# A change to a kernel

A Trainium2 kernel in Tile for eight cores. Each change is traced through the code before it is run; then its result is given, and at the end why.

## The inputs

From the reference program:

~~~python
D_MODEL = 1024
BATCH = 1
SEQ = 1024
DEPTH = 1
HEAD_DIM = 64
N_HEADS_NA = 8
N_HEADS_DIL = 8
N_HEADS = N_HEADS_NA + N_HEADS_DIL
D_NA = N_HEADS_NA * HEAD_DIM
D_DIL = N_HEADS_DIL * HEAD_DIM
D_MIX = D_NA + D_DIL
D_FF = 2816
GRID_W = 64
NA_KH = 8
NA_KW = 16
NA_COL_BLOCK = 16
NA_COL_SPAN = 32
DIL_PATTERNS = ((128, 1), (512, 4), (2048, 16))
DIL_QBLOCK = 128
T5_BUCKETS = 32
T5_MAX_DIST = 1024
NORM_EPS = 1e-6
MASK_VALUE = -1e30
kernel_name = 'hybrid_na_dilated_macaron_layer'
_drawn_inputs = setup_float32
def setup_float32(seed: int = 0) -> dict:
    key = jax.random.key(0)
    ks = jax.random.split(key, 20)
    def nrm(k, shape, scale):
        return jax.random.normal(k, shape, jnp.float32) * scale
    def gain(k, shape):
        return 1.0 + 0.05 * jax.random.normal(k, shape, jnp.float32)
    return {
        'x': nrm(ks[0], (BATCH, SEQ, D_MODEL), 1.0),
        'ffn1_pre_g': gain(ks[1], (DEPTH, D_MODEL)),
        'ffn1_w_gate': nrm(ks[2], (DEPTH, D_MODEL, D_FF), D_MODEL ** -0.5),
        'ffn1_w_up': nrm(ks[3], (DEPTH, D_MODEL, D_FF), D_MODEL ** -0.5),
        'ffn1_w_down': nrm(ks[4], (DEPTH, D_FF, D_MODEL), D_FF ** -0.5),
        'ffn1_post_g': gain(ks[5], (DEPTH, D_MODEL)),
        'mix_pre_g': gain(ks[6], (DEPTH, D_MODEL)),
        'w_qkv': nrm(ks[7], (DEPTH, D_MODEL, 3 * D_MIX), D_MODEL ** -0.5),
        'na_rel_bias': nrm(ks[8], (DEPTH, N_HEADS_NA, 2 * NA_KH - 1, 2 * NA_KW - 1), 0.5),
        't5_rel_bias': nrm(ks[9], (N_HEADS_DIL, T5_BUCKETS), 0.5),
        'na_out_g': gain(ks[10], (DEPTH, D_NA)),
        'dil_out_g': gain(ks[11], (DEPTH, D_DIL)),
        'w_out': nrm(ks[12], (DEPTH, D_MIX, D_MODEL), D_MIX ** -0.5),
        'mix_post_g': gain(ks[13], (DEPTH, D_MODEL)),
        'ffn2_pre_g': gain(ks[14], (DEPTH, D_MODEL)),
        'ffn2_w_gate': nrm(ks[15], (DEPTH, D_MODEL, D_FF), D_MODEL ** -0.5),
        'ffn2_w_up': nrm(ks[16], (DEPTH, D_MODEL, D_FF), D_MODEL ** -0.5),
        'ffn2_w_down': nrm(ks[17], (DEPTH, D_FF, D_MODEL), D_FF ** -0.5),
        'ffn2_post_g': gain(ks[18], (DEPTH, D_MODEL)),
    }
def setup_float32(seed=0):
    import zlib
    import numpy as np
    out = dict(_drawn_inputs(seed))
    spreads = {}
    factors = {'ffn2_post_g': 3.675}
    for name, (base, spread) in spreads.items():
        noise = np.random.default_rng([zlib.crc32(name.encode()), seed]).standard_normal(out[name].shape)
        drawn = base * np.exp(spread * noise) if base else spread * noise
        out[name] = jnp.asarray(drawn.astype(out[name].dtype))
    for name, factor in factors.items():
        out[name] = (out[name] * factor).astype(out[name].dtype)
    return out
def setup_inputs():
    return {k: jnp.asarray(v).astype(jnp.bfloat16) for k, v in setup_float32(0).items()}
~~~

## The kernel

This version passes the check below.

~~~python
import math
import numpy as np
import ml_dtypes
import concourse.bass as bass
from concourse import mybir
from concourse.libnrt import PhysicalAddress, get_dma_mask_from_physical, logical_to_physical_core_id
BF = mybir.dt.bfloat16
F32 = mybir.dt.float32
ALU = mybir.AluOpType
AF = mybir.ActivationFunctionType
AX = mybir.AxisListType
GRP = [list(range(8))]
NF = 11
EPS = 1e-6
NEG = -1e30
WCH = [2, 3, 3, 3]
WD2 = [4, 4, 3]
ALL3 = ("core_a", "core_b", "hbm")
K0 = (0, 8, 24, 32)
DELTA = (0, -8, -8, -16)
ZLEN = 1088
def input_shard_spec():
    return {
        "ffn1_w_gate": (None, None, "hbm"),
        "ffn1_w_up": (None, None, "hbm"),
        "ffn1_w_down": (None, "hbm", None),
        "ffn2_w_gate": (None, None, "hbm"),
        "ffn2_w_up": (None, None, "hbm"),
        "ffn2_w_down": (None, "hbm", None),
        "na_rel_bias": (None, ALL3, None, None),
        "t5_rel_bias": (ALL3, None),
    }
def _bucket(rel):
    n = abs(rel)
    if n < 8:
        b = n
    else:
        b = min(8 + int(np.float32(np.log(np.float32(n) / np.float32(8))) / np.float32(math.log(128)) * np.float32(8)), 15)
    return (16 if rel > 0 else 0) + b
def _bf(a):
    return np.ascontiguousarray(a).astype(ml_dtypes.bfloat16)
def _consts():
    c = {}
    c["ident"] = np.eye(128, dtype=np.float32)
    oh = np.zeros((33, ZLEN), np.float32)
    for u in range(383):
        off = u - 191
        oh[_bucket(off) if abs(off) <= 64 else 32, u] = 1
    for u in range(191):
        off = u - 95
        oh[_bucket(off * 4) if abs(off) <= 64 else 32, 383 + u] = 1
    for u in range(511):
        d = u - 255
        oh[_bucket(d * 4) if d % 4 == 0 else 32, 574 + u] = 1
    oh[32, 1085:] = 1
    c["oh"] = oh
    mk = np.zeros((128, 34), np.float32)
    for p in range(128):
        cb, i, cc = p // 32, p // 16 % 2, p % 16
        st = min(max(16 * cb + cc - 8, 0), 48)
        kc = K0[cb] + np.arange(32)
        mk[127 - p, :32][(kc < st) | (kc >= st + 16)] = NEG
        mk[127 - p, 32 if i else 33] = NEG
    c = {k: _bf(v) for k, v in c.items()}
    c["maskf"] = mk
    return c
SYNC = mybir.DependencyInfo(mybir.DependencyClass.Sync, mybir.DependencyReason.DATA)
G_F1PRE, G_MIXPRE, G_OUT, G_F2PRE, G_F1POST, G_MIXPOST = 0, 8, 16, 24, 32, 40
def kernel(tc, ins, outs):
    nc = tc.nc
    with tc.sbuf_pool(name="sb", bufs=1) as pool, \
            tc.tile_pool(name="dram", bufs=1, space=bass.MemoryType.DRAM) as dpool, \
            tc.psum_pool(name="ps", bufs=1, reuse_waits="tile") as psum:
        with tc.manual_schedule():
            Kernel(tc, nc, pool, dpool, psum, ins, outs).run()
class Post:
    def __init__(self, k, ps, rcv, xb, xres, gp, gn, mul, xob, xo, h):
        self.k, self.ps, self.rcv, self.xb, self.xres, self.gp, self.gn, self.mul, self.xob, self.xo, self.h = \
            k, ps, rcv, xb, xres, gp, gn, mul, xob, xo, h
    def gain(self, c):
        return self.k.gcol[:, c:c + 8].unsqueeze(2).broadcast_to([128, 8, 64])
    def row(self, r):
        return r[:].unsqueeze(1).broadcast_to([128, 8, 64])
    def tile(self, name):
        return self.k.sb([128, 8, 64], BF, name, bufs=2)
    def square(self, ap):
        self.sq = self.tile("psq")
        self.k.nc.scalar.activation(self.sq[:], ap, AF.Square)
    def s1(self):
        self.s1a()
        self.s1b()
    def s1a(self):
        nc = self.k.nc
        y = self.ps
        if self.rcv is not None:
            yt = self.tile("py")
            nc.vector.tensor_tensor(yt[:], self.ps, self.rcv, op=ALU.add)
            y = yt[:]
        self.square(y)
        self.y = y
    def s1b(self):
        self.yg = self.tile("pyg")
        self.k.nc.vector.tensor_tensor(self.yg[:], self.y, self.gain(self.gp), op=ALU.mult)
    def mm(self, ps):
        k, nc = self.k, self.k.nc
        for c in range(8):
            nc.tensor.matmul(ps, lhsT=k.C["ones"][:], rhs=self.sq[:, c, :], start=(c == 0), stop=(c == 7),
                             skip_group_check=True)
        self.s = ps
    def pow(self, mul):
        k, nc = self.k, self.k.nc
        v = k.sb([128, 64], F32, "pv", bufs=2)
        nc.scalar.activation(v[:], self.s, AF.Ln, scale=mul / 1024, bias=k.eps[:, 0:1] if mul == 1.0 else k.eps[:, 1:2])
        r = k.sb([128, 64], BF, "prr", bufs=2)
        nc.scalar.activation(r[:], v[:], AF.Exp, scale=-0.5)
        return r
    def s2(self):
        nc = self.k.nc
        r = self.pow(1.0 / self.mul)
        self.t = self.tile("pt")
        nc.vector.tensor_tensor(self.t[:], self.yg[:], self.row(r), op=ALU.mult)
        nc.vector.tensor_tensor(self.xob, self.t[:], self.xb, op=ALU.add)
        self.square(self.xob)
        self.xg = self.tile("pxg")
        nc.vector.tensor_tensor(self.xg[:], self.xob, self.gain(self.gn), op=ALU.mult)
    def s3(self):
        r = self.pow(1.0)
        self.k.nc.vector.tensor_tensor(self.h, self.xg[:], self.row(r), op=ALU.mult)
    def s4(self):
        self.k.nc.vector.tensor_tensor(self.xo, self.t[:], self.xres, op=ALU.add)
class Kernel:
    def __init__(self, tc, nc, pool, dpool, psum, ins, outs):
        self.tc, self.nc, self.pool, self.dpool, self.psum = tc, nc, pool, dpool, psum
        self.ins, self.outs = ins, outs
        self.chain, self.skews = [], []
        self.turn, self.turn2, self.nrot = 0, 0, 4
    def sb(self, shape, dt, name, bufs=1, tag=None):
        return self.pool.tile(shape, dt, name=name, tag=tag or name, bufs=bufs)
    def bk(self, bank, shape, dt, name):
        return self.psum.tile(shape, dt, name=name, offset=2048 * bank, bufs=1)
    def b1(self, shape, dt, name):
        self.turn += 1
        return self.bk(self.turn % self.nrot, shape, dt, name)
    def b2(self, shape, dt, name):
        self.turn2 += 1
        return self.bk(4 + 2 * (self.turn2 % 2), shape, dt, name)
    def fill(self, n, bank, cols=512):
        t = self.bk(bank, [128, 512], F32, "fill")
        for _ in range(n):
            self.mm(t[:, 0:cols], self.zero[:], self.zero[:].unsqueeze(1).broadcast_to([128, cols // 128, 128]), True)
    def mm(self, out, lhsT, rhs, start=False, stop=True):
        self.nc.tensor.matmul(out, lhsT=lhsT, rhs=rhs, start=start, stop=stop, skip_group_check=True)
    def load(self, out, in_, depth=3, after=None):
        h = self.nc.sync.dma_start(out=out, in_=in_)
        if len(self.chain) >= depth:
            self.tc.add_manual_dep(h.ins, self.chain[-depth].ins.name, SYNC, reason="load depth")
        if after is not None:
            self.tc.add_manual_dep(h.ins, after.ins.name, SYNC, reason="load behind a send")
        self.chain.append(h)
    def run(self):
        self.setup()
        self.load_ffn1()
        self.load_mix()
        self.pre1()
        self.ffn1()
        self.attention()
        self.outproj()
        self.ffn2()
    def const(self, k, eng, tag=None, bufs=1):
        v = self.consts[k]
        d = self.nc.inline_tensor(v, "const_" + k)
        t = self.sb(list(v.shape), F32 if k[-1] == "f" else BF, "c_" + k, tag=tag, bufs=bufs)
        eng.dma_start(out=t[:], in_=d[:, :])
        self.C[k] = t
    def setup(self):
        nc, ins = self.nc, self.ins
        x = ins["x"]
        self.consts, self.C = _consts(), {}
        pid = nc.sync.partition_id()
        self.x2b = self.sb([128, 2, 1024], BF, "x2b")
        nc.sync.dma_start(out=self.x2b[:, 0, :], in_=x[0, bass.ds(pid * 128, 128), :])
        nc.sync.dma_start(out=self.x2b[:, 1, :], in_=x[0, bass.ds(((pid & 6) + (1 - (pid & 1))) * 128, 128), :])
        self.const("ident", nc.scalar)
        self.rows1 = self.sb([8, 128], BF, "grows1")
        nc.scalar.dma_start(out=self.rows1[:], in_=ins["ffn1_pre_g"][0].rearrange("(a b) -> a b", b=128))
        nc.scalar.preload_act_table_set("natural_log_exp_and_others")
        self.gcol = self.sb([128, 48], F32, "gcol")
        self.zero = self.sb([128, 128], BF, "zero")
        nc.vector.memset(self.zero[:], 0.0)
        self.fill(12, 7)
        self.mhalf = self.sb([128, 64], F32, "mhalf")
        nc.gpsimd.memset(self.mhalf[:], -0.5)
        self.eps = self.sb([128, 2], F32, "eps")
        nc.gpsimd.memset(self.eps[:, 0:1], EPS)
        nc.gpsimd.memset(self.eps[:, 1:2], 4 * EPS)
    def setup_late(self):
        nc, ins = self.nc, self.ins
        g = nc.gpsimd
        t5 = self.sb([33, 1], BF, "t5c")
        g.memset(t5[32:33, :], NEG)
        g.dma_start(out=t5[0:32, :], in_=ins["t5_rel_bias"][0].rearrange("(a b) -> a b", b=1))
        self.const("oh", g, tag="oT")
        rrow = self.sb([1, 512], BF, "rrow")
        g.memset(rrow[:], 0.0)
        g.dma_start(out=rrow[:, 16:481], in_=ins["na_rel_bias"][0].rearrange("h a b -> h (a b)"))
        self.t5, self.rrow = t5, rrow
        self.const("maskf", g)
        self.rows = rows = self.sb([40, 128], BF, "grows")
        at = 0
        for n, k in (("mix_pre_g", 8), ("na_out_g", 4), ("dil_out_g", 4), ("ffn2_pre_g", 8),
                     ("ffn1_post_g", 8), ("mix_post_g", 8)):
            g.dma_start(out=rows[at:at + k, :], in_=ins[n][0].rearrange("(a b) -> a b", b=128))
            at += k
    def perms(self):
        nc, I = self.nc, self.C["ident"]
        for n, dt in (("ones", BF), ("pna", BF), ("pdil", BF), ("flip", BF), ("flipd", BF), ("identf", F32), ("pairf", F32)):
            self.C[n] = self.sb([128, 128], dt, "c_" + n)
        C = self.C
        cp = nc.vector.tensor_copy
        nc.vector.memset(C["ones"][:], 1.0)
        for i in range(2):
            cp(C["pna"][:].rearrange("k (i cb cc) -> k i cb cc", i=2, cb=4)[:, i],
               I[:].rearrange("k (cb i cc) -> k i cb cc", i=2, cb=4)[:, i])
        cp(C["pdil"][:].rearrange("k (pos g) -> k g pos", g=4), I[:].rearrange("k (g pos) -> k g pos", g=4))
        cp(C["flip"][:], I[:, ::-1])
        cp(C["flipd"][:].rearrange("k (g pos) -> k g pos", g=4), C["flip"][:].rearrange("k (pos g) -> k g pos", g=4))
        cp(C["identf"][:], I[:])
        for h in range(2):
            nc.vector.tensor_tensor(C["pairf"][:, 64 * h:64 * h + 64], I[:, 0:64], I[:, 64:128], op=ALU.add)
    def wtile(self, i, key, j, k):
        return self.sb([128, 8, k * 128], BF, "w%s%d_%d" % (key, i, j), tag="w%s%d" % (key, j))
    def load_gu(self, i, chunks, after=None):
        W = self.W.setdefault(i, {"g": [], "u": [], "d": []})
        for j in chunks:
            k, at = WCH[j], sum(WCH[:j])
            for key, n in (("g", "gate"), ("u", "up")):
                t = self.wtile(i, key, j, k)
                src = self.ins["ffn%d_w_%s" % (i, n)][0, :, at * 128:(at + k) * 128]
                self.load(t[:], src.rearrange("(c p) f -> p c f", p=128), after=after)
                after = None
                W[key].append(t)
    def load_d(self, i, chunks, tags, after=None):
        at = 0
        for j, k in enumerate(chunks):
            t = self.sb([128, k, 1024], BF, "wd%d_%d" % (i, j), tag=tags[j])
            self.load(t[:], self.ins["ffn%d_w_down" % i][0, at * 128:(at + k) * 128, :].rearrange("(c p) f -> p c f", p=128),
                      after=after)
            after = None
            self.W[i]["d"].append(t)
            at += k
    def load_ffn1(self):
        self.W = {}
        self.load_gu(1, range(4))
        self.load_d(1, WCH, ["wd%d" % j for j in range(4)])
    def load_mix(self):
        self.wqkv = {}
        src = self.ins["w_qkv"][0].rearrange("(c p) f -> p c f", p=128)
        for n in range(2):
            for t in range(3):
                w = self.sb([128, 8, 512], BF, "wq%d%d" % (n, t))
                for h in range(4):
                    a, c = t * 1024 + n * 512, slice(2 * h, 2 * h + 2)
                    self.load(w[:, c, :], src[:, c, a:a + 512], depth=4)
                self.wqkv[n, t] = w
        self.wout = self.sb([128, 8, 1024], BF, "wout")
        for h in range(2):
            self.load(self.wout[:, 4 * h:4 * h + 4, :],
                      self.ins["w_out"][0, 512 * h:512 * h + 512].rearrange("(c p) f -> p c f", p=128))
    def rstd(self, ss, n, mul, w=1):
        nc = self.nc
        v = self.sb([128, w], F32, "v%d" % w, bufs=2)
        nc.vector.tensor_scalar(v[:], ss, mul / n, mul * EPS, op0=ALU.mult, op1=ALU.add)
        r = self.sb([128, w], F32, "r%d" % w, bufs=2)
        nc.gpsimd.tensor_tensor(r[:], v[:], self.mhalf[:, 0:w], op=ALU.pow)
        return r
    def gains(self, rows, at):
        n = rows.shape[0]
        gp = self.b1([128, n], BF, "gp")
        self.nc.tensor.transpose(gp[:], rows[:], self.C["ident"][0:n, 0:n])
        self.nc.vector.tensor_copy(self.gcol[:, at:at + n], gp[:])
    def pre1(self):
        nc = self.nc
        g = self.gcol
        self.xn = self.sb([128, 8, 4, 64], BF, "xn")
        xs, r = [], []
        ss = self.sb([128, 2], F32, "ss1")
        junk = [self.sb([128, 1024], BF, "junk%d" % t, tag=("oT", "on")[t]) for t in range(2)]
        nc.scalar.activation(junk[0][:], self.x2b[:, 0, :], AF.Square, accum_out=ss[:, 0:1])
        nc.vector.scalar_tensor_tensor(junk[1][:], self.x2b[:, 1, :], 1.0, self.x2b[:, 1, :], op0=ALU.mult, op1=ALU.mult,
                                       accum_out=ss[:, 1:2])
        for t in range(2):
            v = self.sb([128, 2], F32, "v1", bufs=2)
            nc.scalar.activation(v[:, 0:1], ss[:, t:t + 1], AF.Ln, scale=1.0 / 1024, bias=self.eps[:, 0:1])
            nc.scalar.activation(v[:, 1:2], v[:, 0:1], AF.Exp, scale=-0.5)
            xs.append(self.sb([128, 1024], BF, "xs", bufs=2))
            nc.vector.tensor_scalar(xs[t][:], self.x2b[:, t, :], v[:, 1:2], None, op0=ALU.mult)
        self.gains(self.rows1, G_F1PRE)
        self.fill(5, 7)
        self.setup_late()
        for t in range(2):
            ps = self.b1([128, 8, 128], BF, "tps")
            for c in range(8):
                nc.tensor.transpose(ps[:, c, :], xs[t][:, c * 128:(c + 1) * 128], self.C["ident"][:])
            pv = ps[:].rearrange("p c (b k) -> p c b k", b=2)
            dst = self.xn[:, :, 2 * t:2 * t + 2]
            self.fill(2 - t, 7)
            nc.vector.tensor_tensor(dst[:, 0:5], pv[:, 0:5],
                                    g[:, 0:5].unsqueeze(2).unsqueeze(3).broadcast_to([128, 5, 2, 64]), op=ALU.mult)
            for c in range(5, 8):
                nc.scalar.activation(dst[:, c], pv[:, c], AF.Copy, scale=g[:, c:c + 1])
        nc.scalar.preload_act_table(AF.Silu)
    def residual(self):
        nc = self.nc
        self.gains(self.rows, G_MIXPRE)
        ps = self.b2([128, 8, 128], BF, "xps")
        for c in range(8):
            nc.tensor.transpose(ps[:, c, :], self.x2b[:, 0, c * 128:(c + 1) * 128], self.C["ident"][:])
        nc.vector.tensor_copy(self.xT[:].rearrange("p b c k -> p c b k"), ps[:].rearrange("p c (b k) -> p c b k", b=2))
    def pair_send(self, cc, dst, src, sem):
        for arm in self.tc.SwitchCoreId([mybir.EngineType.Pool], n=128):
            pd = logical_to_physical_core_id(arm.logical ^ 1, arm.node_id_4, trn_type="TRN2")
            pa = PhysicalAddress.from_phys(pd)
            m = get_dma_mask_from_physical(int(arm) % 128, pd)
            h = cc.remote_dma(dst, src, remote_sem=sem, pid=pa.pnc, routing_id=pa.rid, dma_engine_mask=m)
        cc.wait_inc(sem, bin(m).count("1"), acquire=[dst])
        return h
    def a2a(self, cc, pairs, sem):
        inc = 0
        for d, s in pairs:
            inc += cc.remote_dma_broadcast_einops(d, s, remote_sem=sem, rearrange="R p S f -> S p R f")
        cc.wait_inc(sem, inc, acquire=[d for d, _ in pairs])
        return cc.last_trigger
    def pair_block(self, outs):
        return self.tc.collective(replica_groups=GRP, shared_outs=outs, sems=2, alternate_barrier_sems=True)
    def act_mul(self, ps, hT, f):
        nc = self.nc
        sg = self.sb([128, 256], F32, "sg", bufs=2)
        nc.scalar.activation(sg[:], ps[:, 0, :], AF.Silu)
        nc.vector.tensor_tensor(hT[:, f, :], ps[:, 1, :], sg[:], op=ALU.mult)
    def gu_mm(self, ps, W, f, rhs, cols, first):
        j, k = [(j, k) for j, n in enumerate(WCH) for k in range(n)][f]
        for t, key in enumerate("gu"):
            for c in range(8):
                self.mm(ps[:, t, cols], W[key][j][:, c, k * 128:(k + 1) * 128], rhs(c),
                        first and t == 0 and c == 0, c == 7)
    def gate_up(self, i, xn, hooks={}, hT=None, f0=0):
        if hT is None:
            hT = self.sb([128, NF, 256], BF, "hT")
        for f in range(f0, NF):
            if f in hooks:
                hooks[f]()
            ps = self.b1([128, 2, 256], F32, "gu")
            self.gu_mm(ps, self.W[i], f, (lambda c: xn[:, c]) if i == 1 else (lambda c: xn[:, :, c, :]), slice(0, 256), True)
            self.act_mul(ps, hT, f)
        return hT
    def down_T(self, ps, hT, col, hooks={}):
        for f in range(NF):
            j, k = [(j, k) for j, n in enumerate(WCH) for k in range(n)][f]
            w = self.W[1]["d"][j]
            if f in hooks:
                hooks[f]()
            for c in range(8):
                self.mm(ps[:, c, :], w[:, k, c * 128:(c + 1) * 128], hT[:, f, col:col + 64],
                        f == 0 and c == 0, f == NF - 1)
    def down_L(self, ps, hT, col):
        for f in range(NF):
            j, k = [(j, k) for j, n in enumerate(WD2) for k in range(n)][f]
            w = self.W[2]["d"][j]
            for h in range(2):
                self.mm(ps[64 * h:64 * h + 64, :], hT[:, f, col:col + 64], w[:, k, h * 512:(h + 1) * 512],
                        f == 0, f == NF - 1)
    def evac2(self, dst, src):
        self.nc.vector.tensor_copy(dst[:, 0:256], src[:, 0:256])
        self.nc.scalar.copy(dst[:, 256:512], src[:, 256:512])
    def ffn1(self):
        self.xT = self.sb([128, 2, 8, 64], BF, "xT")
        snd = self.sb([128, 2, 512], BF, "ysnd")
        rcv = self.sb([128, 2, 512], BF, "yrcv")
        self.x1 = self.sb([128, 2, 8, 64], F32, "x1")
        self.x1b = self.sb([128, 2, 8, 64], BF, "x1b")
        h = self.sb([128, 2, 8, 64], BF, "h1")
        P = [Post(self, None, rcv[:, a].rearrange("p (c k) -> p c k", c=8), self.xT[:, a], self.xT[:, a],
                  G_F1POST, G_MIXPRE, 0.25, self.x1b[:, a], self.x1[:, a], h[:, a]) for a in range(2)]
        def part(a, hooks={}):
            ps = self.bk(4 + 2 * a, [128, 8, 64], F32, "D%d" % a)
            self.down_T(ps, hT, 128 + 64 * a, hooks)
            self.nc.vector.tensor_copy(snd[:, a], ps[:].rearrange("p c k -> p (c k)"))
            self.pair_send(cc, rcv[:, a], snd[:, a], cc.sems[a])
        def own(a, hooks={}):
            ps = self.bk(5 + 2 * a, [128, 8, 64], F32, "E%d" % a)
            P[a].ps = ps[:]
            self.down_T(ps, hT, 64 * a, hooks)
        def mid1():
            P[0].mm(sps[:, 0])
            P[0].s2()
        def mid2():
            P[0].mm(sps[:, 1])
            P[0].s3()
        with self.pair_block([rcv[:, 0], rcv[:, 1]]) as cc:
            hT = self.gate_up(1, self.xn, {1: self.bias_z, 2: self.bias_store, 3: self.perms, 4: self.residual, **{f: self.bias_skew for f in range(5, 10)}})
            self.nc.scalar.preload_act_table_set("natural_log_exp_and_others")
            part(0)
            own(0)
            sps = self.bk(4, [128, 2, 64], F32, "sps")
            P[0].s1()
            part(1)
            own(1, {1: mid1, 10: mid2})
            self.bias_sum()
        P[1].s1()
        P[0].s4()
        sps2 = self.bk(5, [128, 2, 64], F32, "sps2")
        def mid(step):
            if step == 3:
                P[1].mm(sps2[:, 0])
                P[1].s2()
            if step == 5:
                P[1].mm(sps2[:, 1])
                P[1].s3()
                P[1].s4()
        self.qkv(h, mid)
    def bias_z(self):
        nc, C, t5 = self.nc, self.C, self.t5
        zps = self.b2([1, 1024], F32, "zps")
        zps2 = self.b2([1, 64], F32, "zps2")
        for a in (0, 512):
            nc.tensor.matmul(zps[:, a:a + 512], lhsT=t5[:], rhs=C["oh"][:, a:a + 512], start=True, stop=True)
        nc.tensor.matmul(zps2[:], lhsT=t5[:], rhs=C["oh"][:, 1024:], start=True, stop=True)
        self.zrow = self.sb([1, ZLEN], BF, "zrow", tag="on")
        nc.vector.tensor_copy(self.zrow[:, 0:1024], zps[:])
        nc.vector.tensor_copy(self.zrow[:, 1024:], zps2[:])
    def bias_store(self):
        zd = self.dpool.tile([1, ZLEN], BF, name="zd")
        self.nc.gpsimd.dma_start(out=zd[:], in_=self.zrow[:])
        rd = self.dpool.tile([1, 512], BF, name="rd")
        self.nc.gpsimd.dma_start(out=rd[:], in_=self.rrow[:])
        self.zt, self.rt = zd[:].tensor, rd[:].tensor
    def bias_skew(self):
        if not self.skews:
            zt = self.zt
            bt1 = self.sb([128, 3, 256], BF, "bt1")
            bt23 = self.sb([128, 672], BF, "bt23")
            raw = self.raw = self.sb([128, 436], BF, "raw", tag="pxg", bufs=2)
            for dst, k, n in ((0, 192, 64), (64, 0, 64), (128, 64, 128)):
                self.skews.append((bt1[:, 0, dst:dst + n], bass.AP(zt, k, [[1, 128], [1, n]])))
            for q in range(4):
                self.skews.append((bt23[32 * q:32 * q + 32, 0:671], bass.AP(zt, 383, [[1, 32], [1, 671]])))
            for cb in range(4):
                for i in range(2):
                    src = bass.AP(self.rt, 16 + DELTA[cb] + 31 * i, [[1, 16], [1, 435]])
                    q = 96 - 32 * cb + 16 * i
                    self.skews.append((raw[q:q + 16, 0:435], src))
            self.bt1, self.bt2, self.bt3 = bt1, bt23[:, 0:160], bt23[:, 191:671]
        for _ in range(3):
            dst, src = self.skews.pop(0)
            self.nc.gpsimd.dma_start(out=dst, in_=src)
    def bias_sum(self):
        g, C, raw, bt1 = self.nc.gpsimd, self.C, self.raw, self.bt1
        for v, hole in ((1, 64), (2, 0)):
            g.tensor_copy(bt1[:, v, :], bt1[:, 0, :])
            g.memset(bt1[:, v, hole:hole + 64], NEG)
        self.nte = self.sb([128, 14, 32], BF, "nte")
        self.nti = self.sb([128, 9, 32], BF, "nti")
        m = C["maskf"]
        r0 = raw[:, 0:434].rearrange("p (a b) -> p a b", b=31)
        r1 = raw[:, 1:435].rearrange("p (a b) -> p a b", b=31)[:, :, 30:31]
        g.tensor_tensor(self.nte[:, :, 0:31], r0, m[:, 0:31].unsqueeze(1).broadcast_to([128, 14, 31]), op=ALU.add)
        g.tensor_tensor(self.nte[:, :, 31:32], r1, m[:, 31:32].unsqueeze(1).broadcast_to([128, 14, 1]), op=ALU.add)
        g.tensor_copy(self.nti[:, 1:8], self.nte[:, 3:10])
        for j in (0, 8):
            a = 32 + j // 8
            g.tensor_scalar(self.nti[:, j], self.nte[:, 2 + j], m[:, a:a + 1], None, op0=ALU.add)
    def qkv(self, h, mid):
        nc = self.nc
        snd = self.sb([128, 3, 8, 128], BF, "qsnd", tag="wd2")
        t1 = self.sb([128, 3, 8, 128], BF, "qk1", tag="wd1")
        t2 = self.sb([128, 3, 8, 128], BF, "qk2", tag="wd3")
        self.qz, self.kz = [t1[:, 0], t1[:, 1]], [t1[:, 2], t2[:, 0]]
        self.vT, self.osnd = t2[:, 1], t2[:, 2].rearrange("p a (n e) -> p n a e", n=2)
        for z in (self.qz, self.kz):
            nc.gpsimd.memset(z[0][64:128], 0.0)
            nc.gpsimd.memset(z[1][0:64], 0.0)
        parts = [slice(0, 64), slice(64, 128)]
        def block(a, n):
            for t in range(3):
                if a == 0:
                    mid(3 * n + t)
                ps = self.b1([128, 4, 64], F32, "qkvps")
                for j in range(4):
                    for c in range(8):
                        self.mm(ps[:, j, :], self.wqkv[n, t][:, c, j * 128:(j + 1) * 128], h[:, a, c, :],
                                j == 0 and c == 0, c == 7)
                for par in range(2):
                    src = ps[parts[par]]
                    dst = snd[parts[n], t].rearrange("p (j e) k -> p e j k", e=2)[:, par]
                    if t == 0 and n == 0:
                        src = src.rearrange("p j (cb cc) -> p j cb cc", cb=4)
                        dst = dst.rearrange("p j (cb i cc) -> p i j cb cc", cb=4, i=2)[:, a]
                    elif t == 0:
                        src = src.rearrange("p j (pos g) -> p j g pos", g=4)
                        dst = dst.rearrange("p j (g b pos) -> p b j g pos", g=4, b=2)[:, a]
                    else:
                        dst = dst[:, :, 64 * a:64 * a + 64]
                    sc = 0.125 if t == 0 else 1.0
                    if par == 0:
                        nc.vector.tensor_scalar(dst, src, sc, None, op0=ALU.mult)
                    else:
                        nc.scalar.activation(dst, src, AF.Copy, scale=sc)
        P = parts
        outs = [z[n][P[n]] for n in range(2) for z in (self.qz, self.kz)] + [self.vT[P[0]], self.vT[P[1]]]
        with self.tc.collective(replica_groups=GRP, shared_outs=outs, sems=2) as cc:
            for a in range(2):
                for n in range(2):
                    block(a, n)
                    if a == 1:
                        pairs = [(z[n][P[n]], snd[P[n], t]) for t, z in ((0, self.qz), (1, self.kz))]
                        pairs.append((self.vT[P[n]], snd[P[n], 2]))
                        tr = self.a2a(cc, pairs, cc.sems[n])
        self.after_qkv = tr
    def v_na_layout(self):
        nc, C = self.nc, self.C
        self.v_na = self.sb([128, 8, 4, 64], BF, "v_na")
        lo = C["ident"][0:64, 0:64]
        vr = self.vT[0:64].rearrange("p a (i c) -> p (a i) c", i=2)
        nc.gpsimd.memset(self.v_na[64:128, 7], 0.0)
        for r0 in range(0, 8, 2):
            ps = self.b1([128, 2, 4, 64], F32, "vps")
            for b in range(2):
                for cb in range(4):
                    for j in range(4):
                        row = 2 * (r0 + b) + j
                        if row < 16:
                            self.mm(ps[32 * j:32 * j + 32, b, cb, :], vr[:, row, K0[cb]:K0[cb] + 32], lo, b == 0 and cb == 0)
            if r0 < 6:
                if r0 % 4:
                    nc.vector.tensor_copy(self.v_na[:, r0:r0 + 2], ps[:])
                else:
                    nc.scalar.copy(self.v_na[:, r0:r0 + 2], ps[:])
            else:
                nc.vector.tensor_copy(self.v_na[:, 6], ps[:, 0])
                nc.vector.tensor_copy(self.v_na[0:64, 7], ps[0:64, 1])
    def v_dil_layout(self):
        nc, C = self.nc, self.C
        v = self.sb([128, 3, 8, 64], BF, "vall", tag="wd0")
        self.v_c, self.v_mix, self.v_cls = v[:, 0], v[:, 1], v[:, 2]
        hi = C["ident"][64:128, 64:128]
        vg = self.vT[64:128].rearrange("p a k -> p (a k)").rearrange("p (y g) -> p y g", g=4)
        ps = self.b1([128, 8, 64], F32, "vps")
        for t in range(8):
            self.mm(ps[:, t, :], self.vT[64:128, t, :], hi, t == 0)
        nc.vector.tensor_copy(self.v_c, ps[:])
        nc.gpsimd.memset(self.v_mix[64:128, 0, :], 0.0)
        nc.gpsimd.memset(self.v_mix[0:64, 7, :], 0.0)
        nc.gpsimd.tensor_copy(self.v_mix[0:64, 0:7, :], self.v_c[0:64, 1:8, :])
        nc.gpsimd.tensor_copy(self.v_mix[64:128, 1:8, :], self.v_c[64:128, 0:7, :])
        ps = self.b1([128, 8, 64], F32, "vps")
        for b in range(2):
            for g in range(4):
                self.mm(ps[:, 4 * b + g, :], vg[:, b * 128:(b + 1) * 128, g], hi, b == 0 and g == 0)
        nc.scalar.copy(self.v_cls, ps[:])
    def softmax(self, S, P, L, n):
        nc = self.nc
        nm = self.sb([128, 1], F32, "nm", bufs=4)
        den = self.sb([128, 1], F32, "den", bufs=4)
        nc.vector.reduce_max(nm[:], S, axis=AX.X, negate=True)
        nc.scalar.activation(P, S, AF.Exp, bias=nm[:], accum_out=den[:])
        return den
    def inverse(self, den):
        rd = self.sb([128, 1], F32, "rd", bufs=4)
        self.nc.vector.reciprocal(rd[:], den[:])
        return rd
    def na_scores(self, T):
        nc, C = self.nc, self.C
        q = self.qz[0][:, T, :]
        kr = self.kz[0].rearrange("p a (i c) -> p (a i) c", i=2)
        s = min(max(2 * T - 4, 0), 8)
        n = 9 if 2 <= T <= 5 else 8
        N = self.b2([128, 512], F32, "N")
        a = s - 2 * T + 6
        bias = self.nti[:] if n == 9 else self.nte[:, a:a + 8, :]
        self.mm(N[:, 0:n * 32], C["flip"][:], bias.rearrange("p a b -> p (a b)"), True)
        for cb in range(4):
            self.mm(N[32 * cb:32 * cb + 32, 0:n * 32], q[:, 32 * cb:32 * cb + 32], kr[:, s:s + n, K0[cb]:K0[cb] + 32])
        P = self.sb([128, 384], BF, "PN", bufs=2)
        if n == 9:
            nc.gpsimd.memset(P[:, 288:384], 0.0)
        rd = self.softmax(N[:, 0:n * 32], P[:, 0:n * 32], n * 32, 0)
        return P, rd, n, s
    def na_flip(self, T, P, rd, n, s):
        nc = self.nc
        nb = 3 if n == 9 else 2
        PT = self.b1([128, 3, 128], BF, "PT")
        for i in range(nb):
            nc.tensor.transpose(PT[:, i, :], P[:, i * 128:(i + 1) * 128], self.C["ident"][:])
        PS = self.sb([128, 3, 128], BF, "PSn", bufs=2)
        nc.vector.tensor_copy(PS[:, 0:nb], PT[:, 0:nb])
        return T, PS, self.inverse(rd), nb, s
    def na_values(self, T, PS, rd, nb, s):
        nc = self.nc
        O = self.b1([128, 64], F32, "O")
        for j in range(nb):
            for cb in range(4):
                self.mm(O[32 * cb:32 * cb + 32, :], PS[:, j, 32 * cb:32 * cb + 32], self.v_na[:, (s + 4 * j) // 2, cb, :], j == 0)
        nc.scalar.activation(self.osnd[:, 0, T, :], O[:], AF.Copy, scale=rd[:])
    def dil_scores(self, T):
        nc, C = self.nc, self.C
        q = self.qz[1][:, T, :]
        kT = self.kz[1].rearrange("p a b -> p (a b)")
        kg = kT.rearrange("p (y g) -> p y g", g=4)
        S = self.b2([128, 1024], F32, "S")
        y0, y1 = max(0, 32 * T - 64), min(256, 32 * T + 96)
        L = y1 - y0
        yp = y0 - (32 * T - 64)
        self.mm(S[:, 0:256], C["flipd"][:], self.bt1[:, 1 if T == 0 else 2 if T == 7 else 0, :], True)
        self.mm(S[:, 256:512], C["flip"][:], self.bt3[:, 224 - 32 * T:480 - 32 * T])
        self.mm(S[:, 512:512 + L], C["flip"][:], self.bt2[:, yp:yp + L], True)
        if T < 7:
            self.mm(S[:, 0:64], q, kT[:, 128 * T + 128:128 * T + 192])
        if T > 0:
            self.mm(S[:, 64:128], q, kT[:, 128 * T - 64:128 * T])
        self.mm(S[:, 128:256], q, kT[:, 128 * T:128 * T + 128])
        for g in range(4):
            self.mm(S[32 * g:32 * g + 32, 256:512], q[:, 32 * g:32 * g + 32], kg[:, :, g])
        for g in range(4):
            self.mm(S[32 * g:32 * g + 32, 512:512 + L], q[:, 32 * g:32 * g + 32], kg[:, y0:y1, g])
        P = self.sb([128, 672], BF, "P", bufs=2)
        rd = self.softmax(S[:, 0:512 + L], P[:, 0:512 + L], 512 + L, 1)
        nc.gpsimd.tensor_tensor(P[:, 256 + y0:256 + y1], P[:, 256 + y0:256 + y1], P[:, 512:512 + L], op=ALU.add)
        return P, rd
    def dil_flip(self, T, P, rd):
        nc = self.nc
        PT = self.b1([128, 4, 128], BF, "PT")
        for i, a in enumerate((128, 0, 256, 384)):
            nc.tensor.transpose(PT[:, i, :], P[:, a:a + 128], self.C["ident"][:])
        PS = self.sb([128, 4, 128], BF, "PSd", bufs=2)
        nc.vector.tensor_copy(PS[:], PT[:])
        return T, PS, self.inverse(rd)
    def dil_values(self, T, PS, rd):
        nc = self.nc
        O = self.b1([128, 64], F32, "O")
        self.mm(O[:], PS[:, 0, :], self.v_c[:, T, :], True)
        self.mm(O[:], PS[:, 1, :], self.v_mix[:, T, :])
        for b in range(2):
            for g in range(4):
                self.mm(O[32 * g:32 * g + 32, :], PS[:, 2 + b, 32 * g:32 * g + 32], self.v_cls[:, 4 * b + g, :])
        nc.scalar.activation(self.osnd[:, 1, T, :], O[:], AF.Copy, scale=rd[:])
    def attention(self):
        nc = self.nc
        self.om = self.sb([128, 2, 8, 64], BF, "om")
        items = [(n, T) for n in range(2) for T in range(8)]
        score, flip, value = (self.na_scores, self.dil_scores), (self.na_flip, self.dil_flip), (self.na_values, self.dil_values)
        self.nrot = 3
        ahead = [score[0](0), score[0](1)]
        self.v_na_layout()
        self.load_gu(2, range(3), after=self.after_qkv)
        self.gL = self.sb([128, 512], BF, "gL")
        for h in range(2):
            nc.sync.dma_start(out=self.gL[64 * h:64 * h + 64, :],
                              in_=self.ins["ffn2_post_g"][0:1, h * 512:(h + 1) * 512].partition_broadcast(64))
        with self.tc.collective(replica_groups=GRP, shared_outs=[self.om[:, 0], self.om[:, 1]], sems=2) as cc:
            done = None
            for i in range(17):
                fl = None
                if i < 16:
                    n, T = items[i]
                    fl = flip[n](T, *ahead.pop(0))
                if i < 14:
                    m, U = items[i + 2]
                    ahead.append(score[m](U))
                if done:
                    value[done[0]](*done[1])
                    if i < 9:
                        self.fill(1, 3, 256)
                if fl:
                    done = (n, fl)
                if i == 5:
                    self.v_dil_layout()
                if i == 8:
                    self.a2a(cc, [(self.om[:, 0], self.osnd[:, 0])], cc.sems[0])
                if i == 12:
                    self.oT = self.sb([128, 8, 128], BF, "oT")
                    self.out_scale(0)
                if i == 14:
                    self.out_flip(0)
            self.a2a(cc, [(self.om[:, 1], self.osnd[:, 1])], cc.sems[1])
    def out_scale(self, n):
        nc = self.nc
        om = self.om[:, n].rearrange("p r e -> p (r e)")
        junk = self.sb([128, 512], BF, "psq", bufs=2)
        v = self.sb([128, 3], F32, "v1", bufs=2)
        nc.scalar.activation(junk[:], om, AF.Square, accum_out=v[:, 0:1])
        nc.scalar.activation(v[:, 1:2], v[:, 0:1], AF.Ln, scale=1.0 / 512, bias=self.eps[:, 0:1])
        nc.scalar.activation(v[:, 2:3], v[:, 1:2], AF.Exp, scale=-0.5)
        self.on = self.sb([128, 512], BF, "on%d" % n, tag="on")
        nc.vector.tensor_scalar(self.on[:], om, v[:, 2:3], None, op0=ALU.mult)
    def out_flip(self, n):
        nc = self.nc
        ps = self.b1([128, 4, 128], BF, "tps")
        for c in range(4):
            nc.tensor.transpose(ps[:, c, :], self.on[:, c * 128:(c + 1) * 128], self.C[("pna", "pdil")[n]][:])
        a = G_OUT + 4 * n
        nc.vector.tensor_tensor(self.oT[:, 4 * n:4 * n + 4, :], ps[:],
                                self.gcol[:, a:a + 4].unsqueeze(2).broadcast_to([128, 4, 128]), op=ALU.mult)
    def outproj(self):
        ps = [self.bk(4 + a, [128, 8, 64], F32, "mixps%d" % a) for a in range(2)]
        sps = [self.bk(6, [128, 4, 64], F32, "sps%d" % a) for a in range(1)][0]
        self.nrot = 4
        def proj(a, cs):
            for c in cs:
                for o in range(8):
                    self.mm(ps[a][:, o, :], self.wout[:, c, o * 128:(o + 1) * 128], self.oT[:, c, 64 * a:64 * a + 64],
                            c == 0 and o == 0, c == 7)
        proj(0, range(4))
        self.out_scale(1)
        proj(1, range(4))
        self.fill(3, 7)
        self.out_flip(1)
        self.fill(2, 7)
        self.x2 = self.sb([128, 2, 8, 64], F32, "x2")
        x2b = self.sb([128, 2, 8, 64], BF, "x2b_", tag="h1")
        xn = self.xn = self.sb([128, 4, 8, 64], BF, "xn2", tag="xn")
        P = [Post(self, ps[a][:], None, self.x1b[:, a], self.x1[:, a], G_MIXPOST, G_F2PRE, 1.0, x2b[:, a], self.x2[:, a],
                  xn[:, a]) for a in range(2)]
        hT = self.hT2 = self.sb([128, NF, 256], BF, "hT2", tag="hT")
        NS = 4
        with self.pair_block([xn[:, 2], xn[:, 3]]) as cc:
            proj(0, range(4, 8))
            P[0].s1()
            proj(1, range(4, 6))
            P[0].mm(sps[:, 0])
            proj(1, range(6, 8))
            P[1].s1a()
            P[0].s2()
            P[1].mm(sps[:, 1])
            self.fill(4, 7)
            P[1].s1b()
            P[0].mm(sps[:, 2])
            self.fill(4, 7)
            P[0].s3()
            self.pair_send(cc, xn[:, 2], xn[:, 0], cc.sems[0])
            P[1].s2()
            gu = [self.b1([128, 2, 256], F32, "gu") for _ in range(NS)]
            own = lambda f, a: self.gu_mm(gu[f], self.W[2], f, lambda c: xn[:, a, c, :], slice(64 * a, 64 * a + 64), a == 0)
            own(0, 0)
            own(1, 0)
            own(2, 0)
            P[1].mm(sps[:, 3])
            P[1].s3()
            self.nc.scalar.preload_act_table(AF.Silu)
            h = self.pair_send(cc, xn[:, 3], xn[:, 1], cc.sems[1])
            P[0].s4()
            P[1].s4()
            own(3, 0)
            for f in range(NS):
                own(f, 1)
            self.load_gu(2, [3], after=h)
            self.load_d(2, WD2, ["wq00", "wq01", "wq02"])
            for f in range(NS):
                self.gu_mm(gu[f], self.W[2], f, lambda c: xn[:, 2:4, c, :], slice(128, 256), False)
                self.act_mul(gu[f], hT, f)
        self.NS = NS
    def x2_natural(self):
        nc = self.nc
        self.x2L = self.sb([128, 2, 512], F32, "x2L", tag="x2b")
        ps = self.bk(4, [128, 2, 512], F32, "x2ps")
        for a in range(2):
            for c in range(8):
                h = c // 4
                nc.tensor.transpose(ps[64 * h:64 * h + 64, a, (c % 4) * 128:(c % 4 + 1) * 128], self.x2[:, a, c, :],
                                    self.C["identf"][:])
        nc.scalar.copy(self.x2L[:, 0], ps[:, 0])
        nc.vector.tensor_copy(self.x2L[:, 1], ps[:, 1])
    def ffn2(self):
        nc, tc = self.nc, self.tc
        hT = self.gate_up(2, self.xn, {7: self.x2_natural}, self.hT2, self.NS)
        snd = self.sb([128, 2, 512], BF, "ysnd2", tag="ysnd")
        rcv = self.sb([128, 2, 512], BF, "yrcv2", tag="yrcv")
        D = [self.bk(b, [128, 512], F32, "D%d" % b) for b in (6, 7, 4, 5)]
        x3 = self.sb([128, 2, 512], BF, "x3", tag="xT")
        every = [self.sb([128, 8, 512], BF, "every%d" % a, tag="wq1%d" % a) for a in range(2)]
        st = [{}, {}]
        def s1(a):
            y = self.sb([128, 512], BF, "py", bufs=2)
            nc.vector.tensor_tensor(y[:], D[2 * a + 1][:], rcv[:, a], op=ALU.add)
            junk = self.sb([128, 512], BF, "psq", bufs=2)
            ss = st[a]["ss"] = self.sb([128, 1], F32, "ss", bufs=2)
            nc.scalar.activation(junk[:], y[:], AF.Square, accum_out=ss[:])
            yg = st[a]["yg"] = self.sb([128, 512], BF, "pyg", bufs=2)
            nc.vector.tensor_tensor(yg[:], y[:], self.gL[:], op=ALU.mult)
        def s2(a):
            ps = self.b1([128, 1], F32, "pp")
            self.mm(ps[:], self.C["pairf"][:], st[a]["ss"][:], True)
            v = self.sb([128, 2], F32, "v1", bufs=2)
            nc.scalar.activation(v[:, 0:1], ps[:], AF.Ln, scale=4.0 / 1024, bias=self.eps[:, 1:2])
            nc.scalar.activation(v[:, 1:2], v[:, 0:1], AF.Exp, scale=-0.5)
            nc.vector.scalar_tensor_tensor(x3[:, a], st[a]["yg"][:], v[:, 1:2], self.x2L[:, a], op0=ALU.mult, op1=ALU.add)
        def out(a):
            inc = cc.remote_dma_broadcast_einops(every[a][:], x3[:, a], remote_sem=cc.sems[2 + a], repeat="R p f -> S p R f")
            cc.wait_inc(cc.sems[2 + a], inc, acquire=[every[a][:]])
            o = self.outs[0][0].rearrange("(r b k) (h f) -> b h k r f", b=2, k=64, h=2)
            for h in range(2):
                nc.sync.dma_start(out=o[a, h], in_=every[a][64 * h:64 * h + 64])
        def part(a):
            self.down_L(D[2 * a], hT, 128 + 64 * a)
            nc.vector.tensor_copy(snd[:, a], D[2 * a][:])
            self.pair_send(cc, rcv[:, a], snd[:, a], cc.sems[a])
        nc.scalar.preload_act_table_set("natural_log_exp_and_others")
        with tc.collective(replica_groups=GRP, shared_outs=[rcv[:, 0], rcv[:, 1], every[0][:], every[1][:]], sems=4) as cc:
            part(0)
            self.down_L(D[1], hT, 0)
            s1(0)
            part(1)
            s2(0)
            out(0)
            self.down_L(D[3], hT, 64)
            s1(1)
            s2(1)
            out(1)
~~~

## The check

Each version is built for the chip and then run in the instruction-level simulator with its race detector on. The run must end, and the outputs must be finite and agree with the reference within bounds. A version can fail by a data race, a semaphore race, a deadlock, NaN or inf, wrong values, a read of memory that it has not written, or a refusal by the build. The simulator fills memory that was never written with NaN and refuses most reads of bytes that still belong to an earlier tile. Tile gives a tile its slot at its first write; tiles of one tag take their slots in the order in which the code first writes them, while other ready work may be reordered; a deadlock over slots is found when the kernel is built.

## Change 1, to the kernel above

~~~diff
--- before.py
+++ after.py
@@ -759,59 +759,116 @@
                 self.act_mul(gu[f], hT, f)
         self.NS = NS
     def x2_natural(self):
-        nc = self.nc
         self.x2L = self.sb([128, 2, 512], F32, "x2L", tag="x2b")
         ps = self.bk(4, [128, 2, 512], F32, "x2ps")
-        for a in range(2):
-            for c in range(8):
-                h = c // 4
-                nc.tensor.transpose(ps[64 * h:64 * h + 64, a, (c % 4) * 128:(c % 4 + 1) * 128], self.x2[:, a, c, :],
-                                    self.C["identf"][:])
-        nc.scalar.copy(self.x2L[:, 0], ps[:, 0])
-        nc.vector.tensor_copy(self.x2L[:, 1], ps[:, 1])
+        tr = self.nc.tensor.transpose
+        for c in range(8):
+            h = 64 * (c // 4)
+            tr(ps[h:h + 64, 0, (c % 4) * 128:(c % 4 + 1) * 128], self.x2[:, 0, c, :], self.C["identf"][:])
+        for c in range(8):
+            q = 32 * (c // 2)
+            for g in range(2):
+                at = 256 * g + 128 * (c % 2)
+                tr(ps[q:q + 32, 1, at:at + 128], self.x2[:, 1, c, 32 * g:32 * g + 32], self.C["identf"][:])
+        self.nc.scalar.copy(self.x2L[:, 0], ps[:, 0])
+        self.nc.vector.tensor_copy(self.x2L[:, 1], ps[:, 1])
+    def tail_consts(self):
+        nc = self.nc
+        q = self.C["quadf"] = self.sb([128, 128], F32, "c_quadf", tag="bt1")
+        p = self.C["pairf"]
+        nc.vector.tensor_tensor(q[:, 0:32], p[:, 0:32], p[:, 32:64], op=ALU.add)
+        for h in range(1, 4):
+            nc.vector.tensor_copy(q[:, 32 * h:32 * h + 32], q[:, 0:32])
+        self.gQ = self.sb([128, 256], BF, "gQ", tag="bt23")
+        for h in range(4):
+            nc.sync.dma_start(out=self.gQ[32 * h:32 * h + 32, :],
+                              in_=self.ins["ffn2_post_g"][0:1, h * 256:(h + 1) * 256].partition_broadcast(32))
+    def down_Q(self, ps, hT, col, fs):
+        for f in fs:
+            j, k = [(j, k) for j, n in enumerate(WD2) for k in range(n)][f]
+            w = self.W[2]["d"][j]
+            for q in range(4):
+                self.mm(ps[32 * q:32 * q + 32], hT[:, f, col:col + 32], w[:, k, q * 256:(q + 1) * 256], f == 0, f == NF - 1)
+    def to_rank0(self, cc, every, sem):
+        total = {}
+        for arm in self.tc.SwitchCoreId([mybir.EngineType.Pool], n=128):
+            r, base = arm.logical % 8, arm.logical - arm.logical % 8
+            phys = lambda k: logical_to_physical_core_id(base + k, arm.node_id_4, trn_type="TRN2")
+            pd = phys(0)
+            if r:
+                pa = PhysicalAddress.from_phys(pd)
+                m = get_dma_mask_from_physical(int(arm) % 128, pd)
+                cc.remote_dma(every[:, r], every[:, 0], remote_sem=sem, pid=pa.pnc, routing_id=pa.rid, dma_engine_mask=m)
+            else:
+                n = sum(bin(get_dma_mask_from_physical(phys(k), pd)).count("1") for k in range(1, 8))
+                cc.wait_inc(sem, n, acquire=[every[:, 1:8]])
     def ffn2(self):
         nc, tc = self.nc, self.tc
-        hT = self.gate_up(2, self.xn, {7: self.x2_natural}, self.hT2, self.NS)
+        hT = self.gate_up(2, self.xn, {5: self.tail_consts, 7: self.x2_natural}, self.hT2, self.NS)
         snd = self.sb([128, 2, 512], BF, "ysnd2", tag="ysnd")
         rcv = self.sb([128, 2, 512], BF, "yrcv2", tag="yrcv")
-        D = [self.bk(b, [128, 512], F32, "D%d" % b) for b in (6, 7, 4, 5)]
-        x3 = self.sb([128, 2, 512], BF, "x3", tag="xT")
-        every = [self.sb([128, 8, 512], BF, "every%d" % a, tag="wq1%d" % a) for a in range(2)]
-        st = [{}, {}]
+        shape = [[128, 8, 512], [128, 8, 256], [128, 8, 256]]
+        every = [self.sb(shape[a], BF, "every%d" % a, tag="wq1%d" % a) for a in range(3)]
+        st = [{}, {}, {}]
+        W = [512, 256, 256]
+        D = [self.bk(7, [128, 512], F32, "Y0"), self.bk(5, [128, 256], F32, "Y1"), self.bk(4, [128, 256], F32, "Y2")]
+        C = self.C
+        def recv(a):
+            src = rcv[:, 0] if a == 0 else rcv[:, 1, 256 * (a - 1):256 * a]
+            self.mm(D[a][:], C["ident"][:], src)
         def s1(a):
-            y = self.sb([128, 512], BF, "py", bufs=2)
-            nc.vector.tensor_tensor(y[:], D[2 * a + 1][:], rcv[:, a], op=ALU.add)
             junk = self.sb([128, 512], BF, "psq", bufs=2)
             ss = st[a]["ss"] = self.sb([128, 1], F32, "ss", bufs=2)
-            nc.scalar.activation(junk[:], y[:], AF.Square, accum_out=ss[:])
+            nc.scalar.activation(junk[:, 0:W[a]], D[a][:], AF.Square, accum_out=ss[:])
             yg = st[a]["yg"] = self.sb([128, 512], BF, "pyg", bufs=2)
-            nc.vector.tensor_tensor(yg[:], y[:], self.gL[:], op=ALU.mult)
+            nc.vector.tensor_tensor(yg[:, 0:W[a]], D[a][:], (self.gQ if a else self.gL)[:], op=ALU.mult)
         def s2(a):
             ps = self.b1([128, 1], F32, "pp")
-            self.mm(ps[:], self.C["pairf"][:], st[a]["ss"][:], True)
+            self.mm(ps[:], C["quadf" if a else "pairf"][:], st[a]["ss"][:], True)
             v = self.sb([128, 2], F32, "v1", bufs=2)
             nc.scalar.activation(v[:, 0:1], ps[:], AF.Ln, scale=4.0 / 1024, bias=self.eps[:, 1:2])
             nc.scalar.activation(v[:, 1:2], v[:, 0:1], AF.Exp, scale=-0.5)
-            nc.vector.scalar_tensor_tensor(x3[:, a], st[a]["yg"][:], v[:, 1:2], self.x2L[:, a], op0=ALU.mult, op1=ALU.add)
+            res = self.x2L[:, 1, 256 * (a - 1):256 * a] if a else self.x2L[:, 0]
+            nc.vector.scalar_tensor_tensor(every[a][:, 0], st[a]["yg"][:, 0:W[a]], v[:, 1:2], res, op0=ALU.mult, op1=ALU.add)
+            self.to_rank0(cc, every[a], cc.sems[2 + a])
         def out(a):
-            inc = cc.remote_dma_broadcast_einops(every[a][:], x3[:, a], remote_sem=cc.sems[2 + a], repeat="R p f -> S p R f")
-            cc.wait_inc(cc.sems[2 + a], inc, acquire=[every[a][:]])
-            o = self.outs[0][0].rearrange("(r b k) (h f) -> b h k r f", b=2, k=64, h=2)
-            for h in range(2):
-                nc.sync.dma_start(out=o[a, h], in_=every[a][64 * h:64 * h + 64])
+            n = W[a] // 128
+            h, k = 1024 // W[a], 64 if a == 0 else 32
+            for j in range(h):
+                dst = self.outs[0][0].rearrange("(r b k) (h f) -> b h k r f", r=8, k=k, h=h)[0 if a == 0 else a + 1, j]
+                (nc.sync, nc.scalar)[j % 2].dma_start(out=dst, in_=every[a][k * j:k * j + k])
         def part(a):
-            self.down_L(D[2 * a], hT, 128 + 64 * a)
-            nc.vector.tensor_copy(snd[:, a], D[2 * a][:])
+            ps = self.bk(6, [128, 512], F32, "Z%d" % a)
+            if a == 0:
+                self.down_L(ps, hT, 128)
+            else:
+                for f in range(NF):
+                    j, k = [(j, k) for j, n in enumerate(WD2) for k in range(n)][f]
+                    w = self.W[2]["d"][j]
+                    for g in range(2):
+                        for q in range(4):
+                            self.mm(ps[32 * q:32 * q + 32, 256 * g:256 * g + 256],
+                                    hT[:, f, 192 + 32 * g:224 + 32 * g], w[:, k, q * 256:(q + 1) * 256],
+                                    f == 0 and g == 0, f == NF - 1)
+            self.evac2(snd[:, a], ps[:])
             self.pair_send(cc, rcv[:, a], snd[:, a], cc.sems[a])
         nc.scalar.preload_act_table_set("natural_log_exp_and_others")
-        with tc.collective(replica_groups=GRP, shared_outs=[rcv[:, 0], rcv[:, 1], every[0][:], every[1][:]], sems=4) as cc:
+        with tc.collective(replica_groups=GRP, shared_outs=[rcv[:, 0], rcv[:, 1]] + [e[:, 1:8] for e in every], sems=5) as cc:
             part(0)
-            self.down_L(D[1], hT, 0)
+            self.down_L(D[0], hT, 0)
+            recv(0)
             s1(0)
             part(1)
             s2(0)
+            self.down_Q(D[1], hT, 64, range(NF))
             out(0)
-            self.down_L(D[3], hT, 64)
+            self.down_Q(D[2], hT, 96, range(5))
+            recv(1)
             s1(1)
+            self.down_Q(D[2], hT, 96, range(5, NF))
+            recv(2)
             s2(1)
+            s1(2)
+            s2(2)
             out(1)
+            out(2)
~~~

### Trace

1. The hunks, in order.
   - `x2_natural`: block 1 is transposed into 32-row quadrants; PSUM banks 4 and 5, `x2L` tag `x2b`.
   - `tail_consts`: new `quadf` (tag `bt1`) and `gQ` (tag `bt23`).
   - `down_Q`: four quadrant matmuls per f.
   - `to_rank0`: replaces the broadcast by sends to rank 0, with the wait inside a rank arm.
   - `ffn2`: hook 5; three `every` tiles (tags `wq10`, `wq11`, `wq12`); `D` in banks 7, 5, 4; `x3` and `py` gone.
   - `recv` adds the received half on TensorE. `s1` and `s2` work on PSUM and on widths 512, 256, 256. `out` reads `every` and uses the sync and scalar queues. `part` uses bank 6 and `evac2`. The block has 5 semaphores and shares `e[:, 1:8]`.

2. `x2_natural`, a=1. For c=0, q=0 and `at` is 0 and 256. For c=3, q=32 and `at` is 128 and 384. For c=7, q=96 and `at` is 128 and 384. Each input is [128, 32] and each output [32, 128], starting on a quadrant. All four quadrants and all 512 columns get written: row 32q+k holds token 32g+k, and column 256g+m holds channel 256q+m. Later `res = x2L[:, 1, 256 * (a - 1):256 * a]` takes g=0 for a=1 and g=1 for a=2, which agrees.

3. `tail_consts`. Hook 5 runs, since f starts at `NS`=4. `pairf[k, m]` is 1 where k%64 equals m%64, so the sum of its columns 0:32 and 32:64 is 1 where k%32 equals m. The three copies fill columns 32 to 127. 512 B fits the 1536 B slot of `bt1`, and 512 B of `gQ` fits that of `bt23`. Both old tiles are last read in `dil_scores`. `gQ` row block h holds gains 256h to 256h+255, which are the channels that `down_Q` puts in quadrant h. Closed.

4. `part(1)` in bank 6. Do the two groups g clear each other? `start` is `f == 0 and g == 0`, once per quadrant q. The Trainium skill's PSUM page says such a matmul clears the whole bank on its quadrant; g=1 then finds clear bits and overwrites, and later f add. Columns 192+32g give `snd[:, 1]` the layout token 32g+k, channel 256q+m. `Z1` follows `Z0` in the same bank, after `evac2` reads it, and the tile dependency orders that.

5. `recv`. `D[0]` is complete after `down_L(D[0], hT, 0)`; the identity matmul with `start=False` adds `rcv[:, 0]` in bf16 to fp32. For a=1 it reads `rcv[:, 1, 0:256]` and for a=2 `rcv[:, 1, 256:512]`, the tokens of columns 64:96 and 96:128. `recv(2)` comes after f=10 of `D[2]`. `recv(1)` interleaves with `D[2]`, but the two are in banks 5 and 4, so no bits are shared. Both banks held `x2ps`, which was read at hook 7. Closed.

6. `s1` and `s2`. `Square` and the vector multiply both read the bank of `D[a]`. Is that a collision? They lie on one tile, so the same-bank accesses of two engines are serialised. The multiply has one PSUM input and one SBUF input. `ss` and `pyg` have two slots for three tiles: the tiles of a=2 need those of a=0 released, whose last reads are in `s2(0)`, issued earlier. `pv`-like temporaries are written before use. No cycle.

7. `every` and its space. The tags `wq10`, `wq11` and `wq12` held [128, 8, 512] bf16 weights, 8192 B; the new tiles are 8192, 4096 and 4096 B. The weights were last read in `qkv`. No growth.

8. Output addresses. For a=0, k=64, h=2, b has length 2 and index 0. For a=1 and a=2, k=32, h=4, b has length 4 and indices 2 and 3: tokens 64 to 95 and 96 to 127 of each rank. Each `every[a][k * j:k * j + k]` is [k, 8, W], which matches `dst`. Closed.

9. The semaphore counts. Rank r from 1 to 7 runs `remote_dma(every[:, r], every[:, 0], ...)`; rank 0 waits for the sum of seven mask popcounts, formed from the same (source, rank 0) pairs. Semaphores 2, 3 and 4 are used once each, and on rank 0 only. Rank 0 does not send. The counts agree, so no hang follows from the arithmetic. How `wait_inc` behaves inside an arm is not printed.

10. Who writes `every[a][:, 1:8]` before `out` reads it? On rank 0, the seven peers do, behind `cc.wait_inc(sem, n, acquire=[every[:, 1:8]])`. On rank 3 the arm takes `if r:`; it sends slot 0 to rank 0's slot 3 and waits for nothing. No line makes any core send to rank 3: `pd = phys(0)` is the only target. The local write is `every[a][:, 0]` in `s2`.

11. Is `out` limited to rank 0? Its body is `for j in range(h):` with `dma_start(out=dst, in_=every[a][k * j:k * j + k])`, outside `SwitchCoreId`; it reads all eight slots on every core. On ranks 1 to 7, slots 1 to 7 have no writer under the name `every`; their bytes last held `wq10`, `wq11` and `wq12`. The removed broadcast with `repeat="R p f -> S p R f"` had filled those slots on every core. Listing `e[:, 1:8]` in `shared_outs` declares a destination but moves no data. Step 9's sound counts therefore cover rank 0 alone.

12. Weighing. The arithmetic, the PSUM groups, the layouts and the counts hold. What remains is a certain read, on seven of eight cores and on every schedule, of bytes that still belong to an earlier tile; it comes first in `out(0)`, before any comparison of values. If the check tolerates it because only rank 0's result is looked at, the version would pass, since rank 0's data is complete. The printed lines point to a refused read as the forecast.

Verdict before the run: it reads memory that it has not written, or goes out of bounds (chance of passing: 36 in 100).

### Result

The version read memory that it had not written, or went out of bounds.

~~~text
concourse.bass_interp.WorkerFailure: Worker process crashed during simulation: 2 (exit code 1), 7 (exit code 1), 8 (exit code 1)
Worker 2 raised RuntimeError: Attempt to read data for sbuf tensor every0_3394 (id: 239) accessed memory that's potentially conflicting with
- wq10_174 (line 138, id: 28)
(The other workers' errors are in this exception's `raised`, and on stderr.)
~~~

## Trying a fix

Steps 10 and 11 found it. Worker 2's read of `every0_3394` (id 239) is `out(0)` reading slots 1 to 7, still bytes of `wq10_174` (id 28, line 138). `every1` and `every2` share the slip. Every core stores all slots, so each needs every slot written.

~~~diff
--- before.py
+++ after.py
@@ -790,17 +790,7 @@
             for q in range(4):
                 self.mm(ps[32 * q:32 * q + 32], hT[:, f, col:col + 32], w[:, k, q * 256:(q + 1) * 256], f == 0, f == NF - 1)
-    def to_rank0(self, cc, every, sem):
-        total = {}
-        for arm in self.tc.SwitchCoreId([mybir.EngineType.Pool], n=128):
-            r, base = arm.logical % 8, arm.logical - arm.logical % 8
-            phys = lambda k: logical_to_physical_core_id(base + k, arm.node_id_4, trn_type="TRN2")
-            pd = phys(0)
-            if r:
-                pa = PhysicalAddress.from_phys(pd)
-                m = get_dma_mask_from_physical(int(arm) % 128, pd)
-                cc.remote_dma(every[:, r], every[:, 0], remote_sem=sem, pid=pa.pnc, routing_id=pa.rid, dma_engine_mask=m)
-            else:
-                n = sum(bin(get_dma_mask_from_physical(phys(k), pd)).count("1") for k in range(1, 8))
-                cc.wait_inc(sem, n, acquire=[every[:, 1:8]])
+    def to_all(self, cc, every, src, sem):
+        inc = cc.remote_dma_broadcast_einops(every[:], src, remote_sem=sem, repeat="R p f -> S p R f")
+        cc.wait_inc(sem, inc, acquire=[every[:]])
     def ffn2(self):
         nc, tc = self.nc, self.tc
@@ -808,4 +798,5 @@
         snd = self.sb([128, 2, 512], BF, "ysnd2", tag="ysnd")
         rcv = self.sb([128, 2, 512], BF, "yrcv2", tag="yrcv")
+        x3 = self.sb([128, 2, 512], BF, "x3", tag="xT")
         shape = [[128, 8, 512], [128, 8, 256], [128, 8, 256]]
         every = [self.sb(shape[a], BF, "every%d" % a, tag="wq1%d" % a) for a in range(3)]
@@ -830,6 +821,7 @@
             nc.scalar.activation(v[:, 1:2], v[:, 0:1], AF.Exp, scale=-0.5)
             res = self.x2L[:, 1, 256 * (a - 1):256 * a] if a else self.x2L[:, 0]
-            nc.vector.scalar_tensor_tensor(every[a][:, 0], st[a]["yg"][:, 0:W[a]], v[:, 1:2], res, op0=ALU.mult, op1=ALU.add)
-            self.to_rank0(cc, every[a], cc.sems[2 + a])
+            src = x3[:, 1, 256 * (a - 1):256 * a] if a else x3[:, 0]
+            nc.vector.scalar_tensor_tensor(src, st[a]["yg"][:, 0:W[a]], v[:, 1:2], res, op0=ALU.mult, op1=ALU.add)
+            self.to_all(cc, every[a], src, cc.sems[2 + a])
         def out(a):
             n = W[a] // 128
@@ -854,5 +846,5 @@
             self.pair_send(cc, rcv[:, a], snd[:, a], cc.sems[a])
         nc.scalar.preload_act_table_set("natural_log_exp_and_others")
-        with tc.collective(replica_groups=GRP, shared_outs=[rcv[:, 0], rcv[:, 1]] + [e[:, 1:8] for e in every], sems=5) as cc:
+        with tc.collective(replica_groups=GRP, shared_outs=[rcv[:, 0], rcv[:, 1]] + [e[:] for e in every], sems=5) as cc:
             part(0)
             self.down_L(D[0], hT, 0)
~~~

Each sender now pushes its piece into its slot on all eight cores, and `acquire=[every[:]]` makes both output queues wait. The separate `x3` keeps a source from being overwritten by rank 0's arriving slot; it takes 2048 B in the equally large `xT` slot. The three-piece split, `recv` and the quadrant layouts stay. The risks are the 256-column broadcasts and a value or ordering fault in the new tail that the refused read hid. Steps 2 to 8 make that unlikely. Chance of passing: 83 in 100.

The patched version was refused by the build.

~~~text
(Matmult: I-3290)Source Kernel "test_kernel:timed_kernel"File "kernel.py",line 767 [INTERNAL_ERROR] [NCC_IBIR151] PSUM partition on transpose matrix multiplication outputs must be 0, got partition 64 instead! - Please open a support ticket at https:/issues/new. You may also be able to obtain more information using the 'XLA_IR_DEBUG' and 'XLA_HLO_DEBUG' environment variables.
~~~

### A second try, on top of the first

The slot read is not reported again; the build refusal now shown is a different fault. The message names line 767, the first `tr` call of `x2_natural`, and output partition 64: for c=4 to 7, `h = 64 * (c // 4)` is 64. The second `tr` likewise starts at q=32, 64 or 96. The passing kernel held the same 64-row form, so why it is refused only now is not shown; likely the new 32-row transposes beside it matter. The repair is to start every transpose at partition 0. Gathering the columns first does so: ordered (h, k) for block 0 and (q, k) for each half of block 1, 128 columns transpose straight into rows 64h+k or 32q+k. The other printed transposes already start at 0.

~~~diff
--- before.py
+++ after.py
@@ -762,13 +762,15 @@
         self.x2L = self.sb([128, 2, 512], F32, "x2L", tag="x2b")
         ps = self.bk(4, [128, 2, 512], F32, "x2ps")
-        tr = self.nc.tensor.transpose
-        for c in range(8):
-            h = 64 * (c // 4)
-            tr(ps[h:h + 64, 0, (c % 4) * 128:(c % 4 + 1) * 128], self.x2[:, 0, c, :], self.C["identf"][:])
-        for c in range(8):
-            q = 32 * (c // 2)
-            for g in range(2):
-                at = 256 * g + 128 * (c % 2)
-                tr(ps[q:q + 32, 1, at:at + 128], self.x2[:, 1, c, 32 * g:32 * g + 32], self.C["identf"][:])
+        xr = self.sb([128, 2, 512], F32, "x2r", tag="x1")
+        cp = self.nc.vector.tensor_copy
+        cp(xr[:, 0].rearrange("p (c h k) -> p h c k", c=4, h=2),
+           self.x2[:, 0].rearrange("p (h c) k -> p h c k", h=2))
+        for g in range(2):
+            cp(xr[:, 1, 256 * g:256 * g + 256].rearrange("p (e q k) -> p q e k", e=2, q=4),
+               self.x2[:, 1, :, 32 * g:32 * g + 32].rearrange("p (q e) k -> p q e k", q=4))
+        for a in range(2):
+            for b in range(4):
+                self.nc.tensor.transpose(ps[:, a, b * 128:(b + 1) * 128], xr[:, a, b * 128:(b + 1) * 128],
+                                         self.C["identf"][:])
         self.nc.scalar.copy(self.x2L[:, 0], ps[:, 0])
         self.nc.vector.tensor_copy(self.x2L[:, 1], ps[:, 1])
~~~

Eight full transposes start at partition 0 and write all 128 rows and all 512 columns of banks 4 and 5, with the layout of trace step 2. `x2r` needs 4096 B, exactly the slot of `x1`, whose last readers are the two `s4` calls. The three copies use at most four dimensions. The remaining risk is another build refusal, or a value fault in the tail that this refusal hid. Chance of passing: 84 in 100.

The patched version passed the check.

The run confirms that the patched version, not run on a chip, passes. The broadcast gives every slot an owner and cures the refused read, but gives up the gather to rank 0; the rest of change 1 stays, its transposes regrouped. Three vector copies and a wait for `x1`'s slot are added.

"likely the new 32-row transposes beside it matter" contradicts a shown run: the failing version held them and reached the simulator, after its build. The first try named no refusal by the build among its risks.

## Why change 1 failed

The rule comes from the check: the simulator refuses most reads of bytes that still belong to an earlier tile. Before the change the `repeat="R p f -> S p R f"` broadcast filled all eight slots on every core. The wait is no substitute: `cc.wait_inc` with `acquire=` orders later reads behind a count and writes no data.

By the code, rank 0's data was complete in the failing version. On a chip the stale bytes would likely spoil only the outputs of ranks 1 to 7; not run.

The second refusal gives its rule in its own text: the output of a transpose matmul must start at PSUM partition 0. Transposes of 128 gathered columns keep it. The kernel before the change and the failing version also held transposes that start at partition 64, and by the check's order both were built before they were simulated. Why the build refused only the version of the first try is therefore open.

The trace in hindsight. Steps 10 and 11 decided it and hold for `every`. One phrase in step 10 is false as written: "No line makes any core send to rank 3". `pair_send` targets `arm.logical ^ 1`, so rank 2 sends into rank 3's `rcv`. The finding needs the statement for `every` alone.

Step 9 left open how `wait_inc` acts inside an arm. It executes nothing there, and a reader after the join waits for the largest count over the arms, up to which the join pads ranks 1 to 7; so step 9's "on rank 0 only" holds for the peers' increments alone. The fault did not turn on it.

Step 12's doubt is settled: the check refuses the read whatever rank 0 holds. Whether the outputs of the other ranks are compared stays open, since the patched version fills them all. Step 2 has the layout right, and the patched version keeps it; it did not ask at which partition a transpose may start.

To carry over. When a broadcast to all cores becomes a gather to one, check every read after it that still runs on all cores: list, for a core that is not the target, who writes each slot it reads.
